# A change to a kernel

A Trainium2 kernel in Tile. Each change is traced through the code before it is run; then its result is given, and at the end why.

## The inputs

From the reference program:

~~~python
D_MODEL = 1024
BATCH = 1
SEQ = 512
DEPTH = 2
N_A_LAYERS = DEPTH // 2
N_B_LAYERS = DEPTH - N_A_LAYERS
D_FF = 4 * D_MODEL
NORM_EPS = 1e-6
NEG = -1e30
DIFF_HEAD_DIM = 64
DIFF_HEADS = D_MODEL // (2 * DIFF_HEAD_DIM)
Q_BLOCK = 128
REL_BUCKETS = 32
REL_MAX_DIST = 128
REL_HEADS = 2 * DIFF_HEADS
NSA_HEAD_DIM = 64
NSA_HEADS = D_MODEL // NSA_HEAD_DIM
NSA_KV_HEADS = 4
NSA_GROUP = NSA_HEADS // NSA_KV_HEADS
CMP_LEN = 32
CMP_STRIDE = 16
CMP_HIDDEN = 256
SLC_LEN = 64
SLC_TOPK = 16
SLC_FORCED_LOCAL = 2
FORCE_BONUS = 1e4
WINDOW = 512
NSA_Q_BLOCK = 32
NSA_IN_COLS = NSA_HEADS * NSA_HEAD_DIM + 3 * NSA_HEADS
KV_COLS = 6 * NSA_KV_HEADS * NSA_HEAD_DIM
DEPTH_2 = 1
D_MIX = D_MODEL
SSD_WIDTH = D_MIX // 2
SSD_HEAD_DIM = 64
SSD_HEADS = SSD_WIDTH // SSD_HEAD_DIM
SSD_GROUPS = 2
SSD_STATE = 128
SSD_CONV = 4
SSD_CHUNK = 128
ATTN_WIDTH = D_MIX // 4
ATTN_HEAD_DIM = 64
ATTN_HEADS = ATTN_WIDTH // ATTN_HEAD_DIM
ATTN_BLOCK = 128
CONV_KERNEL = 31
N_EXPERT_GROUPS = 4
def setup_inputs(seed=0):
    out = dict(first_inputs(seed))
    for name, value in second_inputs(seed + 1).items():
        if name != "x":
            out[name + "_2"] = value
    return out
def setup_inputs(seed=0):
    import zlib
    import numpy as np
    out = dict(_drawn_inputs(seed))
    spreads = {}
    factors = {'attn_norm': 4.241,
     'a_subln': 5.806,
     'kv_ada_b': 6.801,
     'kv_norm': 8.0,
     'cmp_pos': 4.323,
     'norm_mix_g_2': 5.763,
     'ssd_conv_b_2': 6.833,
     'ssd_d_2': 64.0,
     'ssd_norm_g_2': 8.0,
     'fox_f_bias_2': 48.872,
     'fox_norm_g_2': 8.0,
     'cm_conv_b_2': 8.0,
     'cm_ln_g_2': 8.0,
     'cm_ln_b_2': 8.0,
     'norm_ffn_g_2': 5.463,
     'b_router_group_2': 8.0,
     'b_router_expert_2': 8.0,
     'final_norm_g_2': 8.287}
    for name, (base, spread) in spreads.items():
        noise = np.random.default_rng([zlib.crc32(name.encode()), seed]).standard_normal(out[name].shape)
        drawn = base * np.exp(spread * noise) if base else spread * noise
        out[name] = __import__('jax').numpy.asarray(drawn.astype(out[name].dtype))
    for name, factor in factors.items():
        out[name] = (out[name] * factor).astype(out[name].dtype)
    return out
~~~

## The kernel

This version passes the check below. Parts that the changes do not touch are left out, as marked.

~~~python
import math
from contextlib import ExitStack
import numpy as np
import concourse.bass as bass
import concourse.tile as tile
from concourse import mybir
F32 = mybir.dt.float32
F32R = mybir.dt.float32r
I32 = mybir.dt.int32
AF = mybir.ActivationFunctionType
OP = mybir.AluOpType
X = mybir.AxisListType.X
PSUM = bass.MemoryType.PSUM
T = 512
# ... lines 15 to 31 left out
class Net:
    def __init__(self, tc, A, out, dbg=None):
        self.tc, self.nc, self.A, self.out, self.dbg = tc, tc.nc, A, out, dbg or {}
# ... lines 35 to 40 left out
        nc, A = self.nc, self.A
# ... lines 42 to 186 left out
    def linear_out(self, W, h, gt, after=None, late=False):
# ... lines 188 to 221 left out
    def linear_out2(self, W, h, gt, k0, after=None):
# ... lines 223 to 350 left out
        nc, A = self.nc, self.A
# ... lines 352 to 435 left out
        nc, A = self.nc, self.A
# ... lines 437 to 549 left out
        nc, A = self.nc, self.A
# ... lines 551 to 572 left out
        nc, A = self.nc, self.A
# ... lines 574 to 632 left out
        nc, A = self.nc, self.A
# ... lines 634 to 758 left out
        nc, A, c = self.nc, self.A, self.cst
# ... lines 760 to 788 left out
    def hybrid(self, h):
        nc, A = self.nc, self.A
        W = A["w_in_2"][0]
        v2 = self.v2
        with ExitStack() as es:
# ... lines 794 to 798 left out
            U = pool.tile([128, 2, T], F32, name="U")
            CV = pool.tile([128, 2, T], F32, name="CV")
            def gb(m, ps):
                t = self.act.tile([128, T], F32, name="sg", tag="tmp", bufs=3)
                nc.scalar.activation(t, ps, AF.Tanh, scale=0.5)
                nc.vector.scalar_tensor_tensor(U[:, m], t, 1.0, U[:, m], OP.add, OP.mult)
            self.linear(W, 2316, 256, h, lambda m, ps: nc.scalar.activation(U[:, m], ps, AF.Copy, scale=0.5),
# ... lines 806 to 814 left out
            dt = sp[:, :, :8]
            lf = pool.tile([128, 4, 4], F32, name="lf")
            nc.vector.tensor_scalar(lf, sp[:, :, 8:], -1.0, None, op0=OP.mult)
            al = self.alog
            nc.scalar.activation(al, al, AF.Exp)
            da = pool.tile([128, 4, 8], F32, name="da")
            nc.vector.scalar_tensor_tensor(da, dt, -1.0, al[:, None, :].to_broadcast([128, 4, 8]), OP.mult, OP.mult)
            da2 = da.rearrange("p c h -> p (c h)")
            pa, pt = self.mmps("tp"), self.mmps("tp")
            nc.tensor.matmul(pa[:, :32], tri, da2, start=True, stop=True)
            nc.tensor.matmul(pt[:, :32], self.ones, da2, start=True, stop=True)
            acs = pool.tile([128, 4, 8], F32, name="acs")
            nc.vector.tensor_copy(acs.rearrange("p c h -> p (c h)"), pa[:, :32])
            dte = pool.tile([128, 4, 8], F32, name="dte")
            nc.vector.tensor_tensor(dte.rearrange("p c h -> p (c h)"), pt[:, :32],
                                    acs.rearrange("p c h -> p (c h)"), OP.subtract)
            cd = pool.tile([128, 4, 8], F32, name="cd")
            nc.scalar.activation(dte, dte, AF.Exp)
            nc.scalar.activation(cd.rearrange("p c h -> p (c h)"), pt[:, :32], AF.Exp)
            XS = pool.tile([128, 8, T], F32, name="xbc")
            OF = pool.tile([128, 2, T], F32, name="OF")
            w4 = pool.tile([128, 40], F32, name="w4")
            nc.vector.tensor_scalar(w4[:, :32], v2["ssd_conv_w"], 0.5, None, op0=OP.mult)
            nc.vector.tensor_scalar(w4[:, 32:], v2["ssd_conv_b"], 0.5, None, op0=OP.mult)
            def conv4(m, ps):
                c = self.act.tile([128, T], F32, name="cv", tag="tmp", bufs=3)
                t = self.act.tile([128, T], F32, name="cvt", tag="tmp", bufs=3)
                w = lambda j: w4[:, j * 8 + m:j * 8 + m + 1]
                nc.scalar.activation(c, ps, AF.Identity, bias=w(4), scale=w(3))
                for s in (1, 2, 3):
                    nc.vector.scalar_tensor_tensor(c[:, s:], ps[:, :T - s], w(3 - s), c[:, s:], OP.mult, OP.add)
                nc.scalar.activation(t, c, AF.Tanh)
                nc.vector.scalar_tensor_tensor(XS[:, m], t, 1.0, c, OP.add, OP.mult)
            with ExitStack() as fs:
                fp = fs.enter_context(self.tc.tile_pool(name="fox", bufs=1, reuse_waits="tile"))
                Q, K = [], []
                self.linear(W, 1544, 256, h, lambda m, ps: Q.extend(self.qk_stack(fp, ps, "q", f"q{m}", 1)))
                self.linear(W, 1800, 256, h, lambda m, ps: K.extend(self.qk_stack(fp, ps, "k", f"k{m}", 1)))
                V = fp.tile([128, 4, 256], F32, name="V")
                self.linear_tok(W, 2056, 256, h, lambda t, ps: nc.scalar.copy(V[:, t], ps))
                pend = []
                for pr in range(2):
                    pend = self.feed(pend, self.fox_units(fp, pr, Q, K, V, lf, tri, up, OF))
                self.feed(pend, None)
            self.linear(W, 512, 1024, h, conv4)
            sp_ = es.enter_context(self.tc.tile_pool(name="ssd", bufs=1, reuse_waits="tile"))
            Z = sp_.tile([128, 4, T], F32, name="Z")
            self.linear(W, 0, 512, h, lambda m, ps: nc.scalar.activation(Z[:, m], ps, AF.Silu))
            y = h
            self.conv31(U, CV)
            fsq = []
            for m in range(2):
                sq = self.act.tile([128, T], F32, name="sq", tag="tmp", bufs=3)
                nc.scalar.activation(sq, OF[:, m], AF.Square)
                fsq.append(sq)
            rb = self.rs_bc(fsq, 256)
            for m in range(2):
                nc.vector.scalar_tensor_tensor(OF[:, m], OF[:, m], v2["fox_norm_g"][:, m:m + 1], rb, OP.mult, OP.mult)
                self.split(y.full(0, 4 + m), y.full(1, 4 + m), halves(OF[:, m]))
            pm = self.mmps("tp")
            for m in range(2):
                nc.tensor.matmul(pm, self.ones, CV[:, m], start=(m == 0), stop=(m == 1))
            csq = []
            for m in range(2):
                nc.vector.scalar_tensor_tensor(CV[:, m], pm, -1.0 / 256, CV[:, m], OP.mult, OP.add)
                sq = self.act.tile([128, T], F32, name="sq", tag="tmp", bufs=3)
                nc.scalar.activation(sq, CV[:, m], AF.Square)
                csq.append(sq)
            rb = self.rs_bc(csq, 256)
            for m in range(2):
                nc.vector.scalar_tensor_tensor(CV[:, m], CV[:, m], v2["cm_ln_g"][:, m:m + 1], rb, OP.mult, OP.mult)
                nc.scalar.activation(CV[:, m], CV[:, m], AF.Silu, bias=v2["cm_ln_b"][:, m:m + 1])
                self.split(y.full(0, 6 + m), y.full(1, 6 + m), halves(CV[:, m]))
            for i in self.ssd(sp_, XS, Z, dt, da, acs, dte, cd, self.dcol, tri, y):
                pass
            self.linear_out2(A["w_out_2"][0][512:], y, self.need("gt_a2"), 4)
    def conv31(self, U, CV):
        nc, v2 = self.nc, self.v2
        w = lambda j, m: v2["cm_conv_w"][:, j * 2 + m:j * 2 + m + 1]
        for m in range(2):
# ... lines 895 to 902 stand in the diff
        r = self.act.tile([128, 4], F32, name="rcol", tag="rcol", bufs=4)
        self.rsqrt_cols(r, p[:, :4], 1.0 / n)
        p2 = self.mmps("tp")
        self.bcast(r, p2)
        return p2
    def fox_units(self, pool, pr, Q, K, V, lf, tri, up, OF):
        nc = self.nc
        CB = []
        for r in range(2):
            hd = pr * 2 + r
            p = self.mmps("s")
            self.clear(p)
            for c in range(4):
                f = lf[:, c, hd:hd + 1].to_broadcast([128, 128])
                nc.tensor.matmul(p[:, c * 128:(c + 1) * 128], f, tri, start=False, stop=False, skip_group_check=True)
                if c < 3:
                    nc.tensor.matmul(p[:, (c + 1) * 128:], f, self.ones[:, 0:1].to_broadcast([128, 384 - c * 128]),
                                     start=False, stop=False, skip_group_check=True)
            cb = pool.tile([128, T], F32, name=f"cb{r}", tag=f"cb{r}", bufs=1)
            nc.scalar.copy(cb, p)
            CB.append(cb)
        pair = {}
        def unit(i, qb, r):
            n = (qb + 1) * 128
            hd = pr * 2 + r
            u = {}
            def score():
                s = self.mmps("s")
                self.qk(s, [(Q[hd], K[hd][i]) for i in range(2)], qb)
                mn = self.small()
                init = 3e38
                if qb:
                    f = self.small()
                    nc.vector.tensor_tensor_reduce(s[:, :n - 128], s[:, :n - 128], CB[r][:, :n - 128], 1.0, init,
                                                   OP.add, OP.min, f)
                    init = f
                cdg = pool.tile([128, 128], F32, name="cdg", tag="cdg", bufs=3)
                nc.gpsimd.tensor_add(cdg, CB[r][:, n - 128:n], up)
                nc.vector.tensor_tensor_reduce(s[:, n - 128:n], s[:, n - 128:n], cdg, 1.0, init,
                                               OP.add, OP.min, mn)
                P = pool.tile([128, T], F32, name="P", tag="P", bufs=2)
                su = self.small()
                nc.scalar.activation(P[:, :n], s[:, :n], AF.Exp, bias=mn, scale=-1.0, accum_out=su)
                u.update(P=P, su=su)
            def scale():
                rc, P = self.small(), u["P"]
                nc.vector.reciprocal(rc, u["su"])
                nc.vector.tensor_scalar(P[:, :n], P[:, :n], rc, None, op0=OP.mult)
            def turn():
                pair[r] = self.transp(pool, u["P"], qb + 1)
            def value():
                if i == 0:
                    pair["o"] = self.mmps("o")
                    self.clear(pair["o"])
                if r == 0:
                    pair["pt0"] = pair[0]
                    return
                pts, o = (pair["pt0"], pair[1]), pair["o"]
                for kb in range(qb + 1):
                    for j in range(2):
                        hj = pr * 2 + j
                        nc.tensor.matmul(o[j * 64:(j + 1) * 64, qb * 128:n], V[:, kb, hj * 64:(hj + 1) * 64],
                                         pts[j][:, kb * 128:(kb + 1) * 128], start=False, stop=False,
                                         skip_group_check=True)
                if i == 7:
                    nc.scalar.copy(OF[:, pr], o)
            return score, scale, turn, value
        return [unit(qb * 2 + r, qb, r) for qb in range(4) for r in range(2)]
    def ssd(self, pool, XS, Z, dt, da, acs, dte, cd, dcol, tri, y):
        nc = self.nc
        b4 = lambda ap: ap.rearrange("p (c l) -> p c l", c=4)
        XD = pool.tile([128, 4, 512], F32, name="xd")
        BT = pool.tile([128, 3, 256], F32, name="bt")
        for i in range(4):
            p = self.mmps("tp")
            for c in range(4):
                nc.tensor.transpose(p[:, c * 128:(c + 1) * 128], XS[:, i, c * 128:(c + 1) * 128], self.ident)
            xd = XD[:, :, i * 128:(i + 1) * 128].rearrange("p c (h d) -> p c h d", h=2)
            p4 = p.rearrange("p (c h d) -> p c h d", c=4, h=2)
            hs = slice(2 * i, 2 * i + 2)
# ... lines 983 to 1061 left out
        nc, A = self.nc, self.A
# ... lines 1063 to 1250 left out
        nc, A = self.nc, self.A
# ... lines 1252 to 1324 left out
        nc, A = self.nc, self.A
# ... lines 1326 to 1360 left out
        nc, A = self.nc, self.A
# ... lines 1362 to 1374 left out
        nc, A = self.nc, self.A
# ... lines 1376 to 1382 left out
        nc, A = self.nc, self.A
# ... lines 1384 to 1421 left out
        after = self.normed(v0["attn_norm"][:, :8], "sc_a0", "sh_a0")
# ... lines 1423 to 1492 left out
def build(tc, A, out, dbg=None):
# ... lines 1494 to 1498 left out
    arrays, A = {}, {}
# ... lines 1500 to 1502 left out
        A[name] = nc.dram_tensor(f"in_{name}_dram", a.shape, mybir.dt.from_np(a.dtype), kind="ExternalInput").ap()
# ... lines 1504 to 1508 left out
~~~

## The check

Each version is built for the chip and then run in the instruction-level simulator with its race detector on. The run must end, and the outputs must be finite and agree with the reference within bounds. A version can fail by a data race, a semaphore race, a deadlock, NaN or inf, wrong values, a read of memory that it has not written, or a refusal by the build. The simulator fills memory that was never written with NaN and refuses most reads of bytes that still belong to an earlier tile. Tile gives a tile its slot at its first write; tiles of one tag take their slots in the order in which the code first writes them, while other ready work may be reordered; a deadlock over slots is found when the kernel is built.

## Change 1, to the kernel above

~~~diff
--- before.py
+++ after.py
@@ -895,8 +895,8 @@
             nc.scalar.activation(CV[:, m], U[:, m], AF.Identity, bias=v2["cm_conv_b"][:, m:m + 1], scale=w(30, m))
         for s in range(1, 31):
             for m in range(2):
-                nc.vector.scalar_tensor_tensor(CV[:, m, s:], U[:, m, :T - s], w(30 - s, m), CV[:, m, s:],
-                                               OP.mult, OP.add)
+                (nc.gpsimd if m else nc.vector).scalar_tensor_tensor(
+                    CV[:, m, s:], U[:, m, :T - s], w(30 - s, m), CV[:, m, s:], OP.mult, OP.add)
     def rs_bc(self, sqs, n):
         p = self.mmps("tp")
         self.tok_sum(0, p, sqs)
~~~

### Trace

1. The diff has one hunk, inside `conv31`. The tap instruction `scalar_tensor_tensor(CV[:, m, s:], U[:, m, :T - s], w(30 - s, m), CV[:, m, s:], OP.mult, OP.add)` keeps its operands but is issued on `nc.gpsimd` for m = 1 and stays on `nc.vector` for m = 0. It touches `CV` and `U` (both [128, 2, 512] fp32) and the pointer scalar from `v2["cm_conv_w"]`. No pool, tag, PSUM bank or shape changes.

2. Indices, run by hand with T = 512 and `w = lambda j, m: v2["cm_conv_w"][:, j * 2 + m:j * 2 + m + 1]`. For s = 1, m = 1: out `CV[:, 1, 1:]` (511 columns), in `U[:, 1, :511]`, scalar column 29·2+1 = 59. For s = 15: 497 columns, column 31. For s = 30: `CV[:, 1, 30:]` and `U[:, 1, :482]`, 482 columns, column 1. The passing code already reads column 61 in `scale=w(30, m)`, so columns 1 to 59 are in bounds. The engine selection `(nc.gpsimd if m else nc.vector)` puts 30 instructions on GpSimd and 30 on VectorE.

3. Is any GpSimd operand in PSUM? The Trainium skill, "PSUM — Partial Sum Buffer", states that GpSimd has no PSUM access and that such an operand fails the verifier. `U` and `CV` come from `pool.tile(...)`; the line that creates `pool` is left out. The matmul `nc.tensor.matmul(pm, self.ones, CV[:, m], ...)` reads `CV` as its moving operand, and TensorE cannot read PSUM, so `CV` and its pool-mate `U` are in SBUF. The allocation of `v2` is left out; it holds input values and is likely in SBUF. The memory of the operands is legal.

4. Who writes the bytes before the first GpSimd read? `U[:, 1]` is written by `nc.scalar.activation(U[:, m], ps, AF.Copy, scale=0.5)` and updated in `gb` by VectorE. `CV[:, 1]` is written over all 512 columns by `nc.scalar.activation(CV[:, m], U[:, m], AF.Identity, bias=..., scale=w(30, m))`. Both precede the loop, so nothing unwritten is read, and Tile draws the ScalarE-to-GpSimd and VectorE-to-GpSimd edges from the tile accesses.

5. Does the chain on GpSimd race with itself? Trip s reads and writes `CV[:, 1, s:]`, which trip s−1 just wrote. The Trainium skill, "GPSIMD Engine Reference", warns that consecutive Pool instructions are no barrier between cores, and the hazard arises when a core reads partitions another core wrote. Here input and output both start at partition 0 with 128 partitions, so core k reads only partitions 16k to 16k+15, its own. Each trip also carries a tracked read-after-write on `CV`, outside any `tile_critical`.

6. Do the two engines collide? VectorE writes bytes 0 to 2047 of each `CV` row (m = 0), GpSimd bytes 2048 to 4095 (m = 1): disjoint. Both only read `U` and the weights. The shared SBUF port makes one instruction block the other for its duration, which costs time and forms no cycle. No tile is allocated in the hunk, so no slot deadlock can appear. The earlier GpSimd work, `nc.gpsimd.tensor_add(cdg, ...)`, uses other tiles.

7. Readers after the loop: the ones-matmul into `pm`, then `nc.vector.scalar_tensor_tensor(CV[:, m], pm, -1.0 / 256, CV[:, m], ...)`. For m = 1 these now depend on the last GpSimd write, an ordinary cross-engine edge on `CV`. The arithmetic remains fp32 in the same tap order, so the values would agree.

8. Is the instruction itself legal on GpSimd? It combines two tensor streams, a per-partition pointer scalar and two ALU operations in one instruction. The GpSimd page describes `tensor_tensor`, `tensor_copy`, `memset`, `iota`, partition reduce and DMA; `scalar_tensor_tensor` appears in the skill only among VectorE instructions. In the printed kernel every `scalar_tensor_tensor` is on `nc.vector`, and the only printed GpSimd compute is the plain `tensor_add`. The Trainium skill does not say outright whether GpSimd executes this fused form, so no line closes the question. Nothing printed establishes the opcode on that engine, and the check builds for the chip before simulating.

9. Weighing: steps 2 to 7 close bounds, initialisation, ordering, slots and values. The one open item is step 8, and it would be met first, at build time, on the first m = 1 trip (s = 1), independent of schedule. A pass remains possible if GpSimd accepts the fused form, in which case the riskiest access, the in-place chain on `CV[:, 1]`, is closed by matching partitions and the tracked dependency. The evidence leans to the instruction being VectorE-only, so the forecast is a refusal by the build.

Verdict before the run: the build refuses it (chance of passing: 30 in 100).

### Result

The version was refused by the build.

~~~text
ValueError: I-14013: Engine Pool is invalid for TensorScalarPtr instruction. Must be DVE. A scalar_tensor_tensor runs only on the Vector engine (DVE), and the compiler refuses the program. Use nc.vector.scalar_tensor_tensor
  line 1378, in run: self.go()
  line 1484, in go: self.hybrid(h)
  line 864, in hybrid: self.conv31(U, CV)
  line 898, in conv31: (nc.gpsimd if m else nc.vector).scalar_tensor_tensor(
~~~

## Trying a fix

Step 8 found it: I-14013 names Pool and says a scalar_tensor_tensor runs only on DVE, which matches the m = 1 issue at line 898. The repair needs the multiply and the add as separate GpSimd instructions, with a tile for the product.

~~~diff
--- before.py
+++ after.py
@@ -896,6 +896,12 @@
         for s in range(1, 31):
             for m in range(2):
-                (nc.gpsimd if m else nc.vector).scalar_tensor_tensor(
-                    CV[:, m, s:], U[:, m, :T - s], w(30 - s, m), CV[:, m, s:], OP.mult, OP.add)
+                if m:
+                    t = self.act.tile([128, T], F32, name="cvg", tag="tmp", bufs=3)
+                    nc.gpsimd.tensor_tensor(t[:, :T - s], U[:, m, :T - s],
+                                            w(30 - s, m).to_broadcast([128, T - s]), OP.mult)
+                    nc.gpsimd.tensor_add(CV[:, m, s:], CV[:, m, s:], t[:, :T - s])
+                else:
+                    nc.vector.scalar_tensor_tensor(CV[:, m, s:], U[:, m, :T - s], w(30 - s, m), CV[:, m, s:],
+                                                   OP.mult, OP.add)
     def rs_bc(self, sqs, n):
         p = self.mmps("tp")
~~~

GpSimd now gets only two-input tensor instructions, the weight being a broadcast tensor operand instead of a pointer scalar. The new risk is 30 more tiles on the tag "tmp": each dies at its add, before fsq takes its two, so three slots suffice and no space is added. Products and sums stay fp32 in tap order. What remains is whether the broadcast operand builds on GpSimd; a pass is likely. Chance of passing: 88 in 100.

The patched version passed the check.

The run confirms that GpSimd takes the broadcast multiply and the add, and that 30 more tiles on "tmp" bring no slot deadlock; the patched version was not run on a chip. The patch cures the fault: all the m = 1 taps stay on GpSimd. It gives up the fused form there, with 60 GpSimd instructions in place of 30 and 30 tiles for the products. The printed code shows no other `scalar_tensor_tensor` on `nc.gpsimd`.

## Why change 1 failed

The deciding rule comes from the message: a `scalar_tensor_tensor` runs only on the Vector engine. "VectorE: DVE Perf Modes" in the Trainium skill names the instruction among Vector instructions, which agrees. The operands play no part in the refusal: the same ones stand in the passing kernel, where the call was on `nc.vector` for both values of m, and that choice of engine was all that protected these lines.

On a chip. The build refuses this version, so no program exists and nothing reaches a chip.

The trace in hindsight. The forecast was right. Step 8 decided it by asking whether the instruction is legal on GpSimd, but it leaned on indirect evidence, so the finding was partly a guess; the message settles it. Step 3 placed `U` and `CV` from the printed matmul but rested on left-out lines for `v2`, and step 4 on the left-out call that runs `gb`. The start partition 0 in step 5 follows from the printed shape of `U` and `CV`, which fill all 128 partitions. The change as written never ran, so steps 4 to 7 were not tested on it. The patched version, which has GpSimd add in place on `CV[:, 1, s:]` beside VectorE on `CV[:, 0, s:]`, passed with the race detector on and with values within bounds, which agrees with them. The trace named no second fault, and the run of the patched version showed none.

To carry over. When a change moves an instruction to another engine, check first that this engine has the instruction at all, before its operands and ordering. `scalar_tensor_tensor` runs only on VectorE, so it cannot be handed to `nc.gpsimd` even with every operand in SBUF; a separate multiply and add can be.
